# A change to a kernel

A Trainium2 kernel in Tile. Each change is traced through the code before it is run; then its result is given, and at the end why.

## The inputs

From the reference program:

~~~python
D_MODEL = 1024
BATCH = 1
SEQ = 512
DEPTH = 1
CHUNK = 64
Q_BLOCK = 128
HEAD_DIM = 64
N_RET_HEADS = 8
N_FOX_HEADS = 8
RET_WIDTH = N_RET_HEADS * HEAD_DIM
FOX_WIDTH = N_FOX_HEADS * HEAD_DIM
MIX_WIDTH = RET_WIDTH + FOX_WIDTH
N_MEM = 256
N_XATTN_HEADS = 4
XATTN_HEAD_DIM = D_MODEL // N_XATTN_HEADS
D_FF = -(-8 * D_MODEL // (3 * 256)) * 256
ROPE_BASE = 10000.0
EPS = 1e-6
NEG_INF = -1e30
IN_SIZES = (RET_WIDTH, RET_WIDTH, RET_WIDTH, RET_WIDTH, FOX_WIDTH, FOX_WIDTH, FOX_WIDTH, N_FOX_HEADS)
IN_WIDTH = sum(IN_SIZES)
D_CONV = D_MODEL
CONV_K = 3
N_HEADS = D_MODEL // HEAD_DIM
N_KV_HEADS = 4
GROUP = N_HEADS // N_KV_HEADS
D_ATTN = N_HEADS * HEAD_DIM
D_KV = N_KV_HEADS * HEAD_DIM
WINDOW = 128
BLOCK = 128
ROPE_THETA = 10000.0
D_FF_2 = 2816
N_MOD = 9
ADA_INIT = 0.5
NEG_INF_2 = -1e30
IN_SPLITS = [D_CONV, D_CONV, D_CONV, D_ATTN, D_KV, D_KV, D_MODEL, D_MODEL]
IN_OFFSETS = [int(o) for o in np.cumsum(IN_SPLITS)[:-1]]
D_IN = int(sum(IN_SPLITS))
def setup_inputs(seed=0):
    out = dict(first_inputs(seed))
    for name, value in second_inputs(seed + 1).items():
        if name != "x":
            out[name + "_2"] = value
    return out
def setup_inputs(seed=0):
    import zlib
    import numpy as np
    out = dict(_drawn_inputs(seed))
    spreads = {}
    factors = {'g_mix': 2.786,
     'g_ret_out': 6.485,
     'g_fox_q': 8.0,
     'g_fox_k': 8.0,
     'g_xattn': 8.0,
     'g_mem': 8.0,
     'g_xq': 8.0,
     'g_xk': 8.0,
     'g_ffn': 4.097,
     'b_ada_2': 3.341,
     'g_ffn1_2': 8.0,
     'g_mix_2': 3.905,
     'sinks_2': 8.0,
     'g_ffn2_2': 8.0}
    for name, (base, spread) in spreads.items():
        noise = np.random.default_rng([zlib.crc32(name.encode()), seed]).standard_normal(out[name].shape)
        drawn = base * np.exp(spread * noise) if base else spread * noise
        out[name] = __import__('jax').numpy.asarray(drawn.astype(out[name].dtype))
    for name, factor in factors.items():
        out[name] = (out[name] * factor).astype(out[name].dtype)
    return out
~~~

## The kernel

This version passes the check below. Parts that the changes do not touch are left out, as marked.

~~~python
from contextlib import ExitStack
import numpy as np
import concourse.bass as bass
import concourse.tile as tile
from concourse import mybir
F32 = mybir.dt.float32
F32R = mybir.dt.float32r
AF = mybir.ActivationFunctionType
ALU = mybir.AluOpType
T = 512
D = 1024
KD = 8
NMEM = 256
FCH = (8, 7, 7)
# ... lines 15 to 29 left out
class Stream:
    def __init__(self, kb, dma_ahead=3, split_ahead=4):
        self.kb = kb
        self.slabs, self.pieces, self.first = [], [], []
# ... lines 34 to 51 stand in the diff
        kb = self.kb
        s, k0, nk, w = self.pieces[self.n_split]
        src = self.raw[s][:, k0 * w:(k0 + nk) * w]
        n = self.n_split
        hi = kb.sb.tile([128, nk * w], F32R, tag="whi", name=f"whi{n}", bufs=self.split_ahead + 2)
        lo = kb.sb.tile([128, nk * w], F32R, tag="wlo", name=f"wlo{n}", bufs=self.split_ahead + 2)
        kb.split(hi, lo, src)
        self.split[n] = (hi.rearrange("p (k w) -> p k w", k=nk), lo.rearrange("p (k w) -> p k w", k=nk))
        self.n_split += 1
    def pump(self, upto_piece, upto_slab):
        while self.n_dma < min(len(self.slabs), upto_slab):
            self.load()
        while self.n_split < min(len(self.pieces), upto_piece):
            self.cut()
# ... lines 66 to 68 left out
    def take(self):
# ... lines 70 to 76 left out
        for p in range(p0, p1):
            _, k0, nk, _ = self.pieces[p]
            hi, lo = self.split.pop(p)
            got += [(k0 + k, hi[:, k], lo[:, k]) for k in range(nk)]
        return got
class Builder:
    GLOBAL = {"t", "ss", "R", "rc", "rcol", "ident", "bo", "ones256", "inv_d", "eps", "mhalf", "cols", "mods"}
    def __init__(self, ctx, tc, ins, out, taps=None):
        self.tc, self.nc, self.ins, self.out, self.taps = tc, tc.nc, ins, out, taps or {}
        self.sb = ctx.enter_context(tc.tile_pool(name="sb", bufs=1))
        self.acc = ctx.enter_context(tc.tile_pool(name="acc", bufs=3, space=bass.MemoryType.PSUM))
        self.ps = ctx.enter_context(tc.tile_pool(name="ps", bufs=3, space=bass.MemoryType.PSUM))
        self.pvp = ctx.enter_context(tc.tile_pool(name="pvp", bufs=2, space=bass.MemoryType.PSUM))
        self.pool = None
        self.ws = Stream(self)
# ... lines 92 to 97 stand in the diff
            self.pool = None
        if name:
            self.pool = self.tc.tile_pool(name=name, bufs=1)
            self.cur = self.pool.__enter__()
    def name(self, s):
        self.n += 1
        return f"{s}_{self.n}"
    def t(self, shape=(128, T), tag="t", bufs=5, dt=F32):
        pool = self.sb if tag in self.GLOBAL else self.cur
        return pool.tile(list(shape), dt, tag=tag, name=self.name(tag), bufs=bufs)
    def accum(self):
        return self.acc.tile([128, T], F32, tag="acc", name=self.name("acc"))
    def psum(self):
        return self.ps.tile([128, T], F32, tag="ps", name=self.name("ps"))
    def pv(self):
        return self.pvp.tile([128, T], F32, tag="pv", name=self.name("pv"))
# ... lines 114 to 116 left out
    def act(self, out, in_, func, **kw):
        self.nc.scalar.activation(out=out, in_=in_, func=func, **kw)
    def tt(self, out, a, b, op):
        self.nc.vector.tensor_tensor(out=out, in0=a, in1=b, op=op)
    def mul(self, out, a, b):
        self.tt(out, a, b, ALU.mult)
    def add(self, out, a, b):
        self.tt(out, a, b, ALU.add)
    def sub(self, out, a, b):
        self.tt(out, a, b, ALU.subtract)
    def ts(self, out, a, s1, op0):
        self.nc.vector.tensor_scalar(out=out, in0=a, scalar1=s1, scalar2=None, op0=op0)
    def stt(self, out, a, s, b, op0, op1):
        self.nc.vector.scalar_tensor_tensor(out=out, in0=a, scalar=s, in1=b, op0=op0, op1=op1)
    def mm(self, out, lhsT, rhs, start, stop):
        self.nc.tensor.matmul(out, lhsT, rhs, start=start, stop=stop)
    def mm3(self, out, lh, ll, rh, rl, start, stop):
        self.mm(out, lh, rh, start, False)
        self.mm(out, lh, rl, False, False)
        self.mm(out, ll, rh, False, stop)
    def turned(self, out, in_):
        self.nc.tensor.transpose(out, in_, self.ident)
    def split(self, hi, lo, src):
        self.act(hi, src, AF.Copy)
        self.sub(lo, src, hi.bitcast(F32))
    def scaled(self, hi, lo, x, g):
        self.act(hi, x, AF.Copy, scale=g)
        self.stt(lo, x, g, hi.bitcast(F32), ALU.mult, ALU.subtract)
    def step(self):
        while self.bg and next(self.bg[0], self) is self:
            self.bg.pop(0)
    def drain(self, left=0):
        while len(self.bg) > left:
            if next(self.bg[0], self) is self:
                self.bg.pop(0)
    def run(self, todo, steps):
        n = len(todo)
        at = {round(n * (i + 1) / (steps + 1)) for i in range(steps)}
# ... lines 155 to 161 stand in the diff
            if i + 1 in at:
                owed += 1
# ... lines 164 to 170 stand in the diff
        if order:
            ks.sort(key=lambda x: order.index(x[0]))
        todo = [
            (lambda k=k, hi=hi, lo=lo, i=i: self.mm3(ps[:, :n], hi, lo, xh[:, k], xl[:, k], i == 0, i == nk - 1))
            for i, (k, hi, lo) in enumerate(ks)
        ]
        def finish():
# ... lines 178 to 184 stand in the diff
    def halves(self, units, between=lambda sl: None, steps=3):
        self.ws.hold(len(units))
        got = [(self.accum(), self.ws.take()) for _ in units]
        for sl in (slice(0, T // 2), slice(T // 2, T)):
            for (xh, xl, nk, evac), (ps, ks) in zip(units, got):
                self.run([
                    (lambda k=k, hi=hi, lo=lo, i=i: self.mm3(ps[:, sl], hi, lo, xh[:, k, sl], xl[:, k, sl], i == 0, i == nk - 1))
                    for i, (k, hi, lo) in enumerate(ks)
                ], steps)
# ... lines 194 to 202 stand in the diff
            for k, hi, lo in ks:
                k += k0
                self.mm(o, xh[:, k, s], hi, k == 0 and b % 2 == 0, False)
                self.mm(o, xh[:, k, s], lo, False, False)
# ... lines 207 to 228 stand in the diff
        self.nc.gpsimd.tensor_tensor(out=r[:, :nb], in0=c[:, :nb], in1=self.mhalf[:, :nb], op=ALU.pow)
        return r
    def rstd_rows(self, r, n, out=None):
        pr = self.psum()
        for b in range(n // 128):
            self.turned(pr[:, 128 * b:128 * b + 128], r[:, b:b + 1].to_broadcast([128, 128]))
# ... lines 235 to 240 stand in the diff
        self.act(y, l, AF.Exp, scale=-0.5)
        self.stt(l, ms, EPS, y, ALU.add, ALU.mult)
        self.mul(l, l, y)
        self.stt(y, l, -3.0, y, ALU.add, ALU.mult)
        return y
# ... lines 246 to 260 stand in the diff
        at = KD * len(COLS)
        for n, w in EXTRA:
# ... lines 263 to 269 stand in the diff
        self.xh = self.sb.tile([128, KD, T], F32R, tag="xh", name=self.name("xh"), bufs=1)
        self.xl = self.sb.tile([128, KD, T], F32R, tag="xl", name=self.name("xl"), bufs=1)
    def big(self):
        h = self.sb.tile([128, KD, T], F32R, tag="bigh", name=self.name("bigh"), bufs=1)
        l = self.sb.tile([128, KD, T], F32R, tag="bigl", name=self.name("bigl"), bufs=1)
        return h, l
    def rope(self, ps, c, s, hi, lo, scale=None):
# ... lines 277 to 285 left out
        else:
            self.scaled(hi, lo, a, scale)
    def retention(self, g, qk, v, dec, z):
        qh, ql, kh, kl = qk
        vh, vl = v
        pv = [self.pv() for _ in range(2)]
        pend = []
        def weighted():
            e, j, ph, pl, n = pend.pop(0)
# ... lines 295 to 339 stand in the diff
        for e in range(2):
            b = slice(64 * e, 64 * e + 64)
            self.split(hi[b], lo[b], pv[e][b])
    def fox(self, g, qk, v, mh, ml):
        qh, ql, kh, kl = qk
        vh, vl = v
        pv = [self.pv() for _ in range(2)]
        pend = []
        probs = {}
        def weighted():
            e, qp, kp, th, tl = pend.pop(0)
            for jj in range(2):
                j = 2 * kp + jj
                late = j == 2 * qp + 1
# ... lines 354 to 436 stand in the diff
        gfox = self.t((128, 2), "gfox", 1)
        self.ts(gfox[:, 0:1], self.g["g_fox_q"], 0.5 / 8, ALU.mult)
        self.ts(gfox[:, 1:2], self.g["g_fox_k"], -0.5, ALU.mult)
        rcol = self.rstd_cols(ss)
        self.rstd_rows(rcol, T, R)
        tmp = sb.tile([128, KD, T], F32, tag="resid", name="mixtmp", bufs=1)
        rc, rs, zs = tmp[:, 0], tmp[:, 1], tmp[:, 4:8]
        nc.gpsimd.dma_start(rc, ins["c_rope1"][0])
        nc.gpsimd.dma_start(rs, ins["c_rope1"][1])
# ... lines 446 to 455 stand in the diff
        def part(v, g):
            c = slice(128 * (g % 2), 128 * (g % 2) + 128)
            return v[0][:, :, c], v[1][:, :, c]
        def gate(ps, n):
            a, c, e = self.t(), self.t(), self.t()
            self.mul(a, ps, R)
            self.ts(c, a, -80.0, ALU.max)
            self.act(e, c, AF.Exp, scale=-1.0)
            self.act(c, e, AF.Ln, bias=1.0)
            self.act(c, c, AF.Exp, scale=-1.0)
            self.stt(e, e, 1.0, c, ALU.add, ALU.mult)
            self.stt(e, e, -2.0, c, ALU.add, ALU.mult)
            self.mul(a, a, e)
            self.drain(0)
            self.stt(a, a, -1.0, zs[:, n], ALU.mult, ALU.mult)
# ... lines 471 to 476 stand in the diff
                self.mm3(zff[:8], wffh[:, k], wffl[:, k], xh[:, k], xl[:, k], k == 0, k == KD - 1)
            f = [self.t()[:8] for _ in range(3)]
            self.mul(f[0], zff[:8], R[:8])
            self.act(f[1], f[0], AF.Abs, bias=bf)
            self.act(f[1], f[1], AF.Exp, scale=-1.0)
            self.act(f[1], f[1], AF.Ln, bias=1.0)
            nc.vector.tensor_scalar(out=f[0], in0=f[0], scalar1=bf, scalar2=0.0, op0=ALU.add, op1=ALU.min)
            self.sub(f[1], f[1], f[0])
            nc.vector.memset(f[2], 1.0)
            nc.vector.tensor_tensor_scan(out=f[0], data0=f[2], data1=f[1], initial=0.0, op0=ALU.mult, op1=ALU.add)
            self.fcum = self.t(tag="fcum", bufs=1, dt=F32R)
            fz = self.t()
            nc.vector.memset(fz, 0.0)
            nc.vector.tensor_copy(self.fcum, fz)
            for o in (0, 64):
                self.act(self.fcum[o:o + 8], f[0], AF.Copy)
                self.sub(f[2], f[0], self.fcum[o:o + 8].bitcast(F32))
# ... lines 494 to 508 stand in the diff
            filler(*(("v", 1), ("g", 0), ("g", 1), ("v", 2))[g])
            if g == 2:
                forget()
            self.bg.append(self.retention(g, qk, part(vs[g // 2], g), dec, zs[:, g]))
        for g in range(4):
            self.drain(1)
            qk = qk_tiles()
            def evac(ps, n):
                raw = self.t(tag="raw2", bufs=2)
# ... lines 518 to 523 stand in the diff
            self.unit(xh, xl, KD, lambda ps: evac(ps, 1))
            if g < 3:
                filler(*(("g", 2), ("v", 3), ("g", 3))[g])
            self.bg.append(self.fox(g, qk, part(vs[2 + g // 2], g), mh[:, 4 + g], ml[:, 4 + g]))
        self.x = None
        nx = self.t(tag="ss", bufs=2)
# ... lines 530 to 535 left out
        def add(ps, m):
            if self.x is None:
                self.x = sb.tile([128, KD, T], F32, tag="resid", name="x1", bufs=1)
                self.new_xg()
            self.add(self.x[:, m], ps, xs[m])
            fetch(m + 2)
        def tail(m):
            self.tail_xg(m, nx, "g_xattn")
# ... lines 544 to 549 left out
    def tail_xg(self, m, ss, g):
        self.xg(self.x[:, m], m, self.g[g][:, m:m + 1])
        self.squares(ss, self.x[:, m], m)
    def plus(self, ps, m, sl=slice(0, T)):
        self.add(self.x[:, m, sl], ps, self.x[:, m, sl])
    def out_proj(self, h, l, late, add, tail, start=lambda: None, side=lambda: None):
        def evac(ps, m):
# ... lines 557 to 562 stand in the diff
        self.drain()
        start()
        for f in rest:
            f()
        self.ws.hold(0)
        for m in range(3, KD):
            self.unit(h, l, KD, lambda ps: evac(ps, m))
            if m == 3:
                side()
    def memory(self):
        nc, ins, g = self.nc, self.ins, self.g
# ... lines 574 to 589 left out
    def xattn(self, ss):
# ... lines 591 to 593 left out
        self.ts(gq, g["g_xq"], -0.5 / 16, ALU.mult)
        self.ts(gk, g["g_xk"], -0.5, ALU.mult)
        def normed(raws, n, gain, his, los):
            sq, s2 = self.t(), self.t()
# ... lines 598 to 609 stand in the diff
            return raw
        keys, vals = [], []
        for h in range(4):
            raws = [raw_unit(mh, ml, mR, NMEM) for _ in range(2)]
            kh = self.t((128, 2, NMEM), "xkh", 4, F32R)
            kl = self.t((128, 2, NMEM), "xkl", 4, F32R)
            normed(raws, NMEM, gk, [kh[:, 0], kh[:, 1]], [kl[:, 0], kl[:, 1]])
            keys.append((kh, kl))
# ... lines 618 to 622 left out
        R = self.t(tag="R", bufs=2)
        self.rstd_rows(self.rstd_cols(ss), T, R)
        oh, ol = self.big()
        def head(h, qh, ql):
            kh, kl = keys[h]
            vh, vl = vals[h]
            probs = []
            for bp in range(2):
# ... lines 631 to 636 left out
                nm = self.t((128, 4), "xnm", 4)
# ... lines 638 to 661 left out
        for h in range(4):
            self.drain(1)
# ... lines 664 to 669 left out
        ss = self.t(tag="ss", bufs=2)
        self.out_proj(oh, ol, 2, self.plus, lambda m: self.tail_xg(m, ss, "g_ffn"))
        return ss
    def ffn(self, R, add, tail, done=None):
        xh, xl = self.xh, self.xl
# ... lines 675 to 711 left out
    def ada(self):
        nc, ins = self.nc, self.ins
# ... lines 714 to 725 left out
        self.sh, self.gt, self.sc = [], [], []
        for i in range(3):
            sh, sc, gt = (mods[:, KD * (3 * i + j):KD * (3 * i + j) + KD] for j in range(3))
            self.stt(sc, sc, 1.0, self.g[("g_ffn1_2", "g_mix_2", "g_ffn2_2")[i]], ALU.add, ALU.mult)
            if i != 1:
                self.ts(gt, gt, 0.5, ALU.mult)
            self.sh.append(sh)
            self.sc.append(sc)
            self.gt.append(gt)
# ... lines 735 to 747 stand in the diff
        return add
    def window(self, p, qh, ql, k, v, oh, ol):
        kt = p // 4
        kh, kl = k[kt]
        vh, vl = v
        heads = [(2 * kt + e) * 4 + p % 4 for e in range(2)]
        pv = [self.pv() for _ in range(2)]
        probs = {}
        pend = []
        def weighted():
            e, kp, th, tl = pend.pop(0)
            for jj in range(2):
                j = kp + 2 * jj
                n = 256 if j < 3 else 128
# ... lines 762 to 825 stand in the diff
        xh, xl = self.xh, self.xl
        rc, rs = self.t(tag="rc2", bufs=1), self.t(tag="rs2", bufs=1)
        nc.gpsimd.dma_start(rc, ins["c_rope2"][0])
        nc.gpsimd.dma_start(rs, ins["c_rope2"][1])
        self.wmask = self.t((128, 256), "wmask", 1)
        nc.gpsimd.dma_start(self.wmask, ins["c_wmask"])
        self.nsink = self.t((128, 16), "nsink", 1)
        self.ts(self.nsink, self.g["sinks"], -1.0, ALU.mult)
        ch, cl = self.big()
        for i in range(KD):
# ... lines 836 to 839 left out
            def first(ps, sl):
# ... lines 841 to 871 left out
        for p in range(KD):
            self.drain(1)
# ... lines 874 to 880 left out
        self.drain()
# ... lines 882 to 889 left out
        ss, tail = self.squares_tail()
        add = self.gated(1)
        mh, ml = self.xh, self.xl
        def evac(ps, sl, m):
            add(ps[:, sl], m, sl)
            tail(m, sl)
        for m in range(5):
            self.unit(mh, ml, KD, lambda ps: evac(ps, slice(0, T), m))
        self.halves([(mh, ml, KD, lambda ps, sl, m=m: evac(ps, sl, m)) for m in range(5, KD)],
                    lambda sl: self.modulated(ss, 2, sl))
    def squares_tail(self):
        ss = self.t(tag="ss", bufs=2)
        return ss, lambda m, sl: self.squares(ss[:, sl], self.x[:, m, sl], m)
    def plan(self):
# ... lines 904 to 910 stand in the diff
        def ffn(gate, g0, up, u0, down):
            f0 = 0
            for c, n in enumerate(FCH):
# ... lines 914 to 941 left out
    def everything(self, upto=9):
        self.plan()
        self.phase("mix1")
        ss = self.block1_mix()
        self.tap("x1", self.x)
        if upto == 1:
            return self.phase()
        ss = self.xattn(ss)
        self.tap("x2", self.x)
# ... lines 951 to 961 stand in the diff
        n2, tail = self.squares_tail()
        self.ffn(None, self.gated(0), tail, lambda sl: self.modulated(n2, 1, sl))
        self.tap("x4", self.x)
        if upto == 4:
            return self.phase()
        self.phase("mix2")
        self.block2_mix()
        self.tap("x5", self.x)
# ... lines 970 to 983 stand in the diff
    f = {k: np.asarray(v) for k, v in inputs.items()}
    a = {}
    def cols(v):
        return np.ascontiguousarray(v.reshape(-1, 128).T)
# ... lines 988 to 999 left out
    extra = {
# ... lines 1001 to 1008 left out
        "sinks": np.tile(f["sinks_2"].reshape(1, 16), (128, 1)),
# ... lines 1010 to 1027 left out
        k0 = 0
        for c, nk in enumerate(FCH):
# ... lines 1030 to 1034 left out
    heads = [(2 * (p // 4) + e) * 4 + p % 4 for p in range(KD) for e in range(2)]
# ... lines 1036 to 1047 left out
    bo = np.zeros((128, 128), np.float32)
# ... lines 1049 to 1056 left out
    dec = np.zeros((8, 128, T), np.float32)
# ... lines 1058 to 1061 left out
        dec[h] = np.where(t // 64 >= s // 64, d, 0.0) / 8.0
# ... lines 1063 to 1068 left out
    sel = np.zeros((128, 8), np.float32)
# ... lines 1070 to 1078 left out
    ins = {
        k[3:]: nc.dram_tensor(k, v.shape, mybir.dt.from_np(v.dtype), kind="ExternalInput").ap()
        for k, v in arrays.items()
    }
# ... lines 1083 to 1089 left out
~~~

## The check

Each version is built for the chip and then run in the instruction-level simulator with its race detector on. The run must end, and the outputs must be finite and agree with the reference within bounds. A version can fail by a data race, a semaphore race, a deadlock, NaN or inf, wrong values, a read of memory that it has not written, or a refusal by the build. The simulator fills memory that was never written with NaN and refuses most reads of bytes that still belong to an earlier tile. Tile gives a tile its slot at its first write; tiles of one tag take their slots in the order in which the code first writes them, while other ready work may be reordered; a deadlock over slots is found when the kernel is built. The race detector takes semaphore waits and drains, with what follows from them, as order. Queue order serves between TensorE's matmuls and transposes, except in the row-tile case below; on another engine it does not order a compute instruction's write after an earlier compute instruction's read, whatever the distance. It also counts as data races, when nothing orders them, two engines on one PSUM bank and 32-partition quadrant, reads included; two matmuls from different row tiles of one tiling mode into one bank and quadrant; and two Pool instructions in which different Q7 cores both read or both write the same 16 partitions, the cores being counted from each operand's start partition. A wait on an engine's compute instruction covers its earlier compute instructions. Most reads of SBUF or PSUM bytes last written under another tensor's name are refused, padding included.

## Change 1, to the kernel above

~~~diff
--- before.py
+++ after.py
@@ -34,18 +34,21 @@
         self.raw, self.split = {}, {}
         self.n_dma = self.n_split = self.n_use = 0
         self.limit = 1 << 30
+        self.before_load = lambda: None
         self.dma_ahead, self.split_ahead = dma_ahead, split_ahead
-    def add(self, ap, nk, w):
+    def add(self, ap, nk, w, fine=False):
         s = len(self.slabs)
-        self.slabs.append((ap, nk * w))
+        self.slabs.append((ap, nk * w, w if fine else nk * w))
         self.first.append(len(self.pieces))
-        step = 512 // w
+        step = 1 if fine else 512 // w
         for k0 in range(0, nk, step):
             self.pieces.append((s, k0, min(step, nk - k0), w))
     def load(self):
-        ap, cols = self.slabs[self.n_dma]
+        ap, cols, step = self.slabs[self.n_dma]
         t = self.kb.sb.tile([128, cols], F32, tag="raw", name=f"raw{self.n_dma}", bufs=self.dma_ahead)
-        self.kb.nc.sync.dma_start(t, ap)
+        for c in range(0, cols, step):
+            self.before_load()
+            self.kb.nc.sync.dma_start(t[:, c:c + step], ap[:, c:c + step])
         self.raw[self.n_dma] = t
         self.n_dma += 1
     def cut(self):
@@ -92,6 +95,7 @@
         self.deferred = []
         self.bg = []
         self.n = 0
+        self.steps = 4
     def phase(self, name=None):
         if self.pool is not None:
             self.pool.__exit__(None, None, None)
@@ -155,7 +159,7 @@
         owed = 0
         for i, f in enumerate(todo):
             f()
-            if i + 1 == (n + 1) // 2:
+            if i + 1 == max(1, min(n, round(n * 0.3))):
                 later, self.deferred = self.deferred, []
                 for g in later:
                     g()
@@ -164,7 +168,7 @@
             if owed and not self.deferred:
                 self.step()
                 owed -= 1
-    def unit(self, xh, xl, nk, evac, order=None, late=0, steps=3):
+    def unit(self, xh, xl, nk, evac, order=None, late=0, steps=None):
         n = xh.shape[-1]
         ps = self.accum()
         ks = self.ws.take()
@@ -178,7 +182,7 @@
             for f in todo[nk - late:]:
                 f()
             evac(ps)
-        self.run(todo[:nk - late], steps)
+        self.run(todo[:nk - late], steps or self.steps)
         if late:
             return finish
         evac(ps)
@@ -194,9 +198,9 @@
                 evac(ps, sl)
             between(sl)
         self.ws.hold(0)
-    def unit_tm(self, xh, xl, nblk, evac, steps=4):
+    def unit_tm(self, xh, xl, nblk, evac, first=False):
         w = 256
-        pss = [self.accum() for _ in range(nblk // 2)]
+        pss = [self.pv() if first else self.accum() for _ in range(nblk // 2)]
         def part(b, k0, ks):
             o = pss[b // 2][:, (b % 2) * w:(b % 2) * w + w]
             s = slice(128 * b, 128 * b + 128)
@@ -207,22 +211,32 @@
                 self.mm(o, xl[:, k, s], hi, False, k == KD - 1 and b % 2 == 1)
         for h in range(2):
             ks = self.ws.take()
-            self.run([lambda b=b: part(b, 4 * h, ks) for b in range(nblk)], steps // 2)
+            if first:
+                for k in ks:
+                    for b in range(nblk):
+                        part(b, 4 * h, [k])
+                continue
+            self.run([lambda b=b: part(b, 4 * h, ks) for b in range(nblk)], self.steps // 2)
         for b in range(nblk):
             evac(b, pss[b // 2][:, (b % 2) * w:(b % 2) * w + w])
     def squares(self, ss, x, k):
         n = x.shape[-1]
         if k == 0:
             self.act(ss, x, AF.Square)
+            return
+        q = self.t()[:, :n]
+        self.act(q, x, AF.Square)
+        if k == KD - 1:
+            self.last = q
         else:
-            q = self.t()[:, :n]
-            self.act(q, x, AF.Square)
             self.add(ss, ss, q)
     def rstd_cols(self, ss):
         nb = ss.shape[-1] // 128
         pm = self.psum()
         for b in range(nb):
-            self.mm(pm[:, b:b + 1], ss[:, 128 * b:128 * b + 128], self.inv_d, True, True)
+            s = slice(128 * b, 128 * b + 128)
+            self.mm(pm[:, b:b + 1], ss[:, s], self.inv_d, True, False)
+            self.mm(pm[:, b:b + 1], self.last[:, s], self.inv_d, False, True)
         c = self.t((128, 4), tag="rc", bufs=2)
         r = self.t((128, 4), tag="rcol", bufs=3)
         self.ts(c[:, :nb], pm[:, :nb], EPS, ALU.add)
@@ -235,6 +249,15 @@
         if out is not None:
             self.act(out[:, :n], pr[:, :n], AF.Copy)
         return pr
+    def parts(self, sq, n=T):
+        hi, lo = self.t(dt=F32R)[:, :n], self.t(dt=F32R)[:, :n]
+        self.split(hi, lo, sq)
+        return hi, lo
+    def mean(self, w, hi, lo, n=T):
+        ms = self.psum()[:, :n]
+        self.mm(ms, w, hi, True, False)
+        self.mm(ms, w, lo, False, True)
+        return ms
     def newton(self, ms, n=T):
         l, y = self.t()[:, :n], self.t()[:, :n]
         self.act(l, ms, AF.Ln, bias=self.eps)
@@ -246,15 +269,18 @@
     def consts(self):
         nc, ins = self.nc, self.ins
         self.ident = self.t((128, 128), "ident", 1)
-        self.bo = self.t((128, 128), "bo", 1)
-        self.ones256 = self.t((128, 128), "ones256", 1)
+        self.bo = self.t((128, 128), "bo", 1, F32R)
+        self.ones256 = self.t((128, 128), "ones256", 1, F32R)
+        bo = self.t((128, 128), "t")
+        ones = self.t((128, 128), "t")
         self.inv_d = self.t((128, 1), "inv_d", 1)
         self.eps = self.t((128, 1), "eps", 1)
         self.mhalf = self.t((128, 4), "mhalf", 1)
         nc.vector.memset(self.inv_d, 1.0 / D)
         nc.vector.memset(self.eps, EPS)
         nc.vector.memset(self.mhalf, -0.5)
-        nc.vector.memset(self.ones256, 1.0 / 256)
+        nc.vector.memset(ones, 1.0 / 256)
+        nc.vector.tensor_copy(self.ones256, ones)
         self.cols = self.t((128, NCOL), "cols", 1)
         nc.sync.dma_start(self.cols, ins["cols"])
         self.g = {g: self.cols[:, KD * i:KD * i + KD] for i, g in enumerate(COLS)}
@@ -263,7 +289,8 @@
             self.g[n] = self.cols[:, at:at + w]
             at += w
         nc.gpsimd.dma_start(self.ident, ins["c_ident"])
-        nc.gpsimd.dma_start(self.bo, ins["c_bo"])
+        nc.gpsimd.dma_start(bo, ins["c_bo"])
+        nc.gpsimd.tensor_copy(self.bo, bo)
     def xg(self, x, k, g):
         self.scaled(self.xh[:, k], self.xl[:, k], x, g)
     def new_xg(self):
@@ -295,45 +322,36 @@
             self.mm3(pv[e][:, T - n:], vh[:, j], vl[:, j], ph[:, :n], pl[:, :n], j == 0, j == 3)
         for j in range(4):
             n = T - 128 * j
-            pss = []
             for e in range(2):
                 b = slice(64 * e, 64 * e + 64)
                 ps = self.psum()
                 s = slice(128 * j, 128 * j + 128)
                 self.mm3(ps[:, :n], kh[b, s], kl[b, s], qh[b, 128 * j:], ql[b, 128 * j:], True, True)
-                pss.append(ps)
-            while pend:
-                weighted()
-            for e in range(2):
+                if len(pend) > 2:
+                    weighted()
                 pf = self.t()
-                self.mul(pf[:, :n], pss[e][:, :n], dec[e][:, :n])
-                ph = self.t(tag="ph", bufs=3, dt=F32R)
-                pl = self.t(tag="pl", bufs=3, dt=F32R)
+                self.mul(pf[:, :n], ps[:, :n], dec[e][:, :n])
+                ph = self.t(tag="ph", bufs=4, dt=F32R)
+                pl = self.t(tag="pl", bufs=4, dt=F32R)
                 self.split(ph[:, :n], pl[:, :n], pf[:, :n])
                 pend.append((e, j, ph, pl, n))
-            yield
+                yield
         while pend:
             weighted()
-        ret = self.t(tag="raw2", bufs=2)
+            yield
+        xc = self.t(tag="raw2", bufs=2)
         for e in range(2):
             b = slice(64 * e, 64 * e + 64)
-            self.act(ret[b], pv[e][b], AF.Copy)
+            self.act(xc[b], pv[e][b], AF.Copy)
+        sq = self.t(tag="sq2", bufs=2)
+        self.act(sq, xc, AF.Square)
+        sq = self.parts(sq)
         yield
-        m = self.psum()
-        self.mm(m, self.bo, ret, True, True)
-        xc = self.t(tag="sq2", bufs=2)
-        self.sub(xc, ret, m)
-        sq = self.t()
-        self.act(sq, xc, AF.Square)
-        yield
-        va = self.psum()
-        self.mm(va, self.bo, sq, True, True)
+        va = self.mean(self.bo, *sq)
         c = self.newton(va)
         self.stt(z, xc, self.gret[:, g:g + 1], c, ALU.mult, ALU.mult)
     def fox_norm(self, raw, sq, gcol, hi, lo):
-        ms = self.psum()
-        self.mm(ms, self.bo, sq, True, True)
-        c = self.newton(ms)
+        c = self.newton(self.mean(self.bo, *sq))
         self.stt(c, raw, gcol, c, ALU.mult, ALU.mult)
         self.split(hi, lo, c)
     def head_out(self, pv, hi, lo):
@@ -354,83 +372,82 @@
                 o = pv[e][:, 256 * qp + 128 * late:256 * qp + 256]
                 w = slice(256 * jj, 256 * jj + 256 - 128 * late)
                 self.mm3(o, vh[:, j], vl[:, j], th[:, w], tl[:, w], j == 0, late)
-        def scores(i):
+        def scores(i, e):
             n = 128 * (i + 1)
-            pss = []
+            h = 2 * g + e
+            b = slice(64 * e, 64 * e + 64)
+            ps = self.psum()[:, :n]
+            self.mm(ps, self.sel[b, h:h + 1].to_broadcast([64, 128]), self.fcum[b, :n], True, False)
+            s = slice(128 * i, 128 * i + 128)
+            self.mm3(ps, qh[b, s], ql[b, s], kh[b, :n], kl[b, :n], False, True)
+            if len(pend) > 2:
+                weighted()
+            p = self.t((128, n), tag=f"pr{e}{i}", bufs=1)
+            probs[e, i] = p
+            nm = self.t((128, 2), tag="nm", bufs=6)
+            self.nc.vector.tensor_tensor_reduce(
+                out=p, in0=ps, in1=self.cmask[:, T - n:], scale=1.0, scalar=3e38,
+                op0=ALU.add, op1=ALU.min, accum_out=nm[:, 0:1])
+            self.act(p, p, AF.Exp, scale=-1.0, bias=nm[:, 0:1], accum_out=nm[:, 1:2])
+            self.nc.vector.reciprocal(out=nm[:, 1:2], in_=nm[:, 1:2])
+            self.ts(p, p, nm[:, 1:2], ALU.mult)
+        def turn(qp, kp, e):
+            n = 512 if kp < qp else 384
+            tp = self.psum()
+            for jj in range(2):
+                for ii in range(2):
+                    if kp == qp and jj > ii:
+                        continue
+                    o = 256 * jj + 128 * ii - 128 * (kp == qp and jj == 1)
+                    s = slice(128 * (2 * kp + jj), 128 * (2 * kp + jj) + 128)
+                    self.turned(tp[:, o:o + 128], probs[e, 2 * qp + ii][:, s])
+            if len(pend) > 2:
+                weighted()
+            th = self.t(tag="ph", bufs=4, dt=F32R)
+            tl = self.t(tag="pl", bufs=4, dt=F32R)
+            self.split(th[:, :n], tl[:, :n], tp[:, :n])
+            pend.append((e, qp, kp, th, tl))
+        for f, *a in ((scores, 0), (scores, 1), (scores, 2), (scores, 3), (turn, 0, 0), (turn, 1, 0), (turn, 1, 1)):
+            if f == turn and a == [1, 0]:
+                yield
             for e in range(2):
-                h = 2 * g + e
-                b = slice(64 * e, 64 * e + 64)
-                ps = self.psum()[:, :n]
-                self.mm(ps, self.sel[b, h:h + 1].to_broadcast([64, 128]), self.fcum[b, :n], True, False)
-                s = slice(128 * i, 128 * i + 128)
-                self.mm3(ps, qh[b, s], ql[b, s], kh[b, :n], kl[b, :n], False, True)
-                pss.append(ps)
-            while pend:
-                weighted()
-            for e in range(2):
-                p = self.t(tag=f"pr{e}", bufs=3)
-                probs[e, i] = p
-                nm = self.t((128, 2), tag="nm", bufs=8)
-                self.nc.vector.tensor_tensor_reduce(
-                    out=p[:, :n], in0=pss[e], in1=self.cmask[:, T - n:], scale=1.0, scalar=3e38,
-                    op0=ALU.add, op1=ALU.min, accum_out=nm[:, 0:1])
-                self.act(p[:, :n], p[:, :n], AF.Exp, scale=-1.0, bias=nm[:, 0:1], accum_out=nm[:, 1:2])
-                self.nc.vector.reciprocal(out=nm[:, 1:2], in_=nm[:, 1:2])
-                self.ts(p[:, :n], p[:, :n], nm[:, 1:2], ALU.mult)
-        def turn(qp, kp):
-            n = 512 if kp < qp else 384
-            tps = []
-            for e in range(2):
-                tp = self.psum()
-                for jj in range(2):
-                    for ii in range(2):
-                        if kp == qp and jj > ii:
-                            continue
-                        o = 256 * jj + 128 * ii - 128 * (kp == qp and jj == 1)
-                        s = slice(128 * (2 * kp + jj), 128 * (2 * kp + jj) + 128)
-                        self.turned(tp[:, o:o + 128], probs[e, 2 * qp + ii][:, s])
-                tps.append(tp)
-            while pend:
-                weighted()
-            for e in range(2):
-                th = self.t(tag="ph", bufs=3, dt=F32R)
-                tl = self.t(tag="pl", bufs=3, dt=F32R)
-                self.split(th[:, :n], tl[:, :n], tps[e][:, :n])
-                pend.append((e, qp, kp, th, tl))
-        for f, *a in ((scores, 0), (scores, 1), (scores, 2), (turn, 0, 0), (scores, 3), (turn, 1, 0), (turn, 1, 1)):
-            f(*a)
-            yield
+                f(*a, e)
+                yield
         while pend:
             weighted()
-        yield
+            yield
         self.head_out(pv, mh, ml)
     def block1_mix(self):
         nc, ins, sb = self.nc, self.ins, self.sb
         nc.scalar.preload_act_table_set("natural_log_exp_and_others")
         x0 = sb.tile([128, KD, T], F32, tag="resid", name="x0", bufs=1)
-        for k in range(KD):
-            nc.scalar.dma_start(x0[:, k], ins["xT"][:, k])
         self.consts()
+        ks = iter(range(KD))
+        def load_x():
+            for k in ks:
+                nc.sync.dma_start(x0[:, k], ins["xT"][:, k])
+                return
+        self.ws.before_load = load_x
+        self.ws.pump(0, 2)
+        self.ws.before_load = lambda: None
         ss = self.t(tag="ss", bufs=2)
         R = self.t(tag="R", bufs=2)
         self.new_xg()
         xh, xl = self.xh, self.xl
         for k in range(KD):
-            if k % 2 == 0:
-                self.ws.pump(min(6, k + 2), 3)
+            self.ws.pump(min(6, k + 1), 3)
             self.xg(x0[:, k], k, self.g["g_mix"][:, k:k + 1])
         for k in range(KD):
             self.squares(ss, x0[:, k], k)
         wff = self.t((128, KD, 8), "wff", 1)
         wffh = self.t((128, KD, 8), "wffh", 1, F32R)
         wffl = self.t((128, KD, 8), "wffl", 1, F32R)
-        nc.gpsimd.dma_start(wff, ins["w_ff"])
+        nc.sync.dma_start(wff, ins["w_ff"])
         self.cmask = self.t(tag="cmask", bufs=1)
-        nc.gpsimd.dma_start(self.cmask, ins["c_cmask"])
+        nc.sync.dma_start(self.cmask, ins["c_cmask"])
         self.sel = self.t((128, 8), "sel", 1, F32R)
         sel32 = self.t((128, 8), "sel32", 1)
-        nc.gpsimd.dma_start(sel32, ins["c_sel"])
-        nc.vector.tensor_copy(self.sel, sel32)
+        nc.sync.dma_start(sel32, ins["c_sel"])
         bf = self.g["b_forget"][:8]
         self.gret = self.t((128, 4), "gret", 1)
         self.ts(self.gret, self.g["g_ret"], -0.5, ALU.mult)
@@ -446,10 +463,20 @@
         self.mul(rc, rc, R)
         self.mul(rs, rs, R)
         mh, ml = self.big()
-        def values():
+        def values(centred, first=False):
             h = self.t((128, 4, 256), "vh", 2, F32R)
             l = self.t((128, 4, 256), "vl", 2, F32R)
-            self.unit_tm(xh, xl, 4, lambda b, ps: self.scaled(h[:, b], l[:, b], ps, rcol[:, b:b + 1]))
+            def evac(b, ps):
+                r = rcol[:, b:b + 1]
+                if not centred:
+                    return self.scaled(h[:, b], l[:, b], ps, r)
+                v = self.t()[:, :256].rearrange("p (h d) -> p h d", h=4)
+                m = self.t((128, 4), tag="nm", bufs=6)
+                self.act(v, ps.rearrange("p (h d) -> p h d", h=4), AF.Copy, scale=r)
+                nc.vector.tensor_reduce(out=m, in_=v, op=ALU.add, axis=mybir.AxisListType.X)
+                self.stt(v, m.rearrange("p (h o) -> p h o", o=1).to_broadcast([128, 4, 64]), -1.0 / 64, v, ALU.mult, ALU.add)
+                self.split(h[:, b], l[:, b], v.rearrange("p h d -> p (h d)"))
+            self.unit_tm(xh, xl, 4, evac, first=first)
             return h, l
         def qk_tiles():
             return [self.t(tag=n, bufs=2, dt=F32R) for n in ("qh", "ql", "kh", "kl")]
@@ -471,6 +498,7 @@
             self.split(mh[:, n], ml[:, n], a)
         vs = {}
         def forget():
+            nc.vector.tensor_copy(self.sel, sel32)
             self.split(wffh, wffl, wff)
             zff = self.accum()
             for k in range(KD):
@@ -494,15 +522,15 @@
                 self.act(self.fcum[o + 32:o + 40], f[2], AF.Copy)
         def filler(kind, n):
             if kind == "v":
-                vs[n] = values()
+                vs[n] = values(n < 2)
             else:
                 self.unit(xh, xl, KD, lambda ps: gate(ps, n))
-        vs[0] = values()
+        vs[0] = values(True, True)
         for g in range(4):
             self.drain(1)
-            dec = [tmp[:, 2], tmp[:, 3]] if g % 2 == 0 else [self.t(tag="pr0", bufs=3), self.t(tag="pr1", bufs=3)]
+            dec = [tmp[:, 2], tmp[:, 3]] if g % 2 == 0 else [self.t(tag="pr03", bufs=1), self.t(tag="pr13", bufs=1)]
             for e in range(2):
-                nc.gpsimd.dma_start(dec[e], ins["c_decay"][2 * g + e])
+                (nc.gpsimd if g % 2 == 0 else nc.sync).dma_start(dec[e], ins["c_decay"][2 * g + e])
             qk = qk_tiles()
             self.unit(xh, xl, KD, lambda ps: self.rope(ps, rc, rs, qk[0], qk[1]))
             self.unit(xh, xl, KD, lambda ps: self.rope(ps, rc, rs, qk[2], qk[3]))
@@ -518,6 +546,7 @@
                 self.mul(raw, ps, R)
                 sq = self.t(tag="sq2", bufs=2)
                 self.act(sq, raw, AF.Square)
+                sq = self.parts(sq)
                 hi, lo = qk[2 * n:2 * n + 2]
                 self.deferred.append(lambda: self.fox_norm(raw, sq, gfox[:, n:n + 1], hi, lo))
             self.unit(xh, xl, KD, lambda ps: evac(ps, 0))
@@ -557,6 +586,7 @@
             add(ps, m)
             tail(m)
         rest = []
+        self.drain(1)
         self.ws.hold(3)
         for m in range(3):
             rest.append(self.unit(h, l, KD, lambda ps, m=m: evac(ps, m), order=list(range(KD)), late=late, steps=4))
@@ -598,12 +628,13 @@
             self.act(sq[:, :n], raws[0][:, :n], AF.Square)
             self.act(s2[:, :n], raws[1][:, :n], AF.Square)
             self.add(sq[:, :n], sq[:, :n], s2[:, :n])
-            ms = self.psum()
-            self.mm(ms[:, :n], self.ones256, sq[:, :n], True, True)
-            c = self.newton(ms[:, :n], n)
-            for i in range(2):
-                self.stt(raws[i][:, :n], raws[i][:, :n], gain[:, i:i + 1], c, ALU.mult, ALU.mult)
-                self.split(his[i][:, :n], los[i][:, :n], raws[i][:, :n])
+            sq = self.parts(sq[:, :n], n)
+            def rest():
+                c = self.newton(self.mean(self.ones256, *sq, n), n)
+                for i in range(2):
+                    self.stt(raws[i][:, :n], raws[i][:, :n], gain[:, i:i + 1], c, ALU.mult, ALU.mult)
+                    self.split(his[i][:, :n], los[i][:, :n], raws[i][:, :n])
+            self.deferred.append(rest)
         def raw_unit(xh, xl, r, n):
             raw = self.t(tag="xraw", bufs=3)
             self.unit(xh, xl, KD, lambda ps: self.mul(raw[:, :n], ps[:, :n], r))
@@ -735,13 +766,21 @@
     def modulated(self, ss, i, sl):
         if sl.start == 0:
             self.new_xg()
-        pr = self.rstd_rows(self.rstd_cols(ss[:, sl]), sl.stop - sl.start)[:, :sl.stop - sl.start]
+        n = sl.stop - sl.start
+        R = self.t((128, n), tag="R", bufs=2)
+        pr = self.rstd_rows(self.rstd_cols(ss[:, sl]), n, R)[:, :n]
         for k in range(KD):
-            t = self.t()[:, :sl.stop - sl.start]
-            self.stt(t, self.x[:, k, sl], self.sc[i][:, k:k + 1], pr, ALU.mult, ALU.mult)
-            sh = self.sh[i][:, k:k + 1]
-            self.act(self.xh[:, k, sl], t, AF.Identity, bias=sh)
-            self.stt(self.xl[:, k, sl], t, sh, self.xh[:, k, sl].bitcast(F32), ALU.add, ALU.subtract)
+            t = self.t()[:, :n]
+            sh, sc = self.sh[i][:, k:k + 1], self.sc[i][:, k:k + 1]
+            hi, lo = self.xh[:, k, sl], self.xl[:, k, sl]
+            if k in (2, 5, 7):
+                self.nc.gpsimd.tensor_tensor(out=t, in0=self.x[:, k, sl], in1=R, op=ALU.mult)
+                self.nc.gpsimd.tensor_scalar(out=t, in0=t, scalar1=sc, scalar2=sh, op0=ALU.mult, op1=ALU.add)
+                self.split(hi, lo, t)
+            else:
+                self.stt(t, self.x[:, k, sl], sc, pr, ALU.mult, ALU.mult)
+                self.act(hi, t, AF.Identity, bias=sh)
+                self.stt(lo, t, sh, hi.bitcast(F32), ALU.add, ALU.subtract)
     def gated(self, i):
         def add(ps, m, sl):
             self.stt(self.x[:, m, sl], ps, self.gt[i][:, m:m + 1], self.x[:, m, sl], ALU.mult, ALU.add)
@@ -762,64 +801,57 @@
                 w = slice(256 * jj, 256 * jj + n)
                 c = slice(128 * kt, 128 * kt + 128)
                 self.mm3(pv[e][:, 128 * j:128 * j + n], vh[:, j, c], vl[:, j, c], th[:, w], tl[:, w], j == 0, j == 3)
-        def scores(qp):
-            pss = []
-            for e in range(2):
-                b = slice(64 * e, 64 * e + 64)
-                ps = self.psum().rearrange("p (b m) -> p b m", b=2)
-                for i in range(2):
-                    q0 = 128 * (2 * qp + i)
-                    k0 = max(0, q0 - 128)
-                    s, m = slice(q0, q0 + 128), slice(k0, q0 + 128)
-                    self.mm3(ps[:, i, k0 - q0 + 128:], qh[b, s], ql[b, s], kh[b, m], kl[b, m], True, True)
-                pss.append(ps)
-            while pend:
+        def scores(qp, e):
+            b = slice(64 * e, 64 * e + 64)
+            ps = self.psum().rearrange("p (b m) -> p b m", b=2)
+            for i in range(2):
+                q0 = 128 * (2 * qp + i)
+                k0 = max(0, q0 - 128)
+                s, m = slice(q0, q0 + 128), slice(k0, q0 + 128)
+                self.mm3(ps[:, i, k0 - q0 + 128:], qh[b, s], ql[b, s], kh[b, m], kl[b, m], True, True)
+            if len(pend) > 1:
                 weighted()
             los = [128 if qp == 0 and i == 0 else 0 for i in range(2)]
+            a = self.t((128, 2, 256), f"wp{e}", 2)
+            probs[e, qp] = a
+            nm = self.t((128, 6), "wnm", 6)
+            for i, lo in enumerate(los):
+                self.nc.vector.tensor_tensor_reduce(
+                    out=a[:, i, lo:], in0=ps[:, i, lo:], in1=self.wmask[:, lo:], scale=1.0, scalar=3e38,
+                    op0=ALU.add, op1=ALU.min, accum_out=nm[:, i:i + 1])
+            h = heads[e]
+            self.ts(nm[:, 0:2], nm[:, 0:2], self.nsink[:, h:h + 1], ALU.min)
+            for i, lo in enumerate(los):
+                self.act(a[:, i, lo:], a[:, i, lo:], AF.Exp, scale=-1.0, bias=nm[:, i:i + 1],
+                         accum_out=nm[:, 2 + i:3 + i])
+            self.act(nm[:, 4:6], nm[:, 0:2], AF.Exp, bias=self.g["sinks"][:, h:h + 1])
+            self.add(nm[:, 2:4], nm[:, 2:4], nm[:, 4:6])
+            self.nc.vector.reciprocal(out=nm[:, 2:4], in_=nm[:, 2:4])
+            for i, lo in enumerate(los):
+                self.ts(a[:, i, lo:], a[:, i, lo:], nm[:, 2 + i:3 + i], ALU.mult)
+        def turn(kp, e):
+            n = 512 if kp == 0 else 384
+            tp = self.psum()
+            for jj in range(2):
+                j = kp + 2 * jj
+                for q in (j, j + 1):
+                    if q > 3:
+                        continue
+                    o = 256 * jj + 128 * (q - j)
+                    s = slice(128, 256) if q == j else slice(0, 128)
+                    self.turned(tp[:, o:o + 128], probs[e, q // 2][:, q % 2, s])
+            if len(pend) > 1:
+                weighted()
+            th, tl = self.t(tag="wth", bufs=2, dt=F32R), self.t(tag="wtl", bufs=2, dt=F32R)
+            self.split(th[:, :n], tl[:, :n], tp[:, :n])
+            pend.append((e, kp, th, tl))
+        for f, a in ((scores, 0), (scores, 1), (turn, 0), (turn, 1)):
             for e in range(2):
-                a = self.t((128, 2, 256), f"wp{e}", 2)
-                probs[e, qp] = a
-                nm = self.t((128, 6), "wnm", 6)
-                for i, lo in enumerate(los):
-                    self.nc.vector.tensor_tensor_reduce(
-                        out=a[:, i, lo:], in0=pss[e][:, i, lo:], in1=self.wmask[:, lo:], scale=1.0, scalar=3e38,
-                        op0=ALU.add, op1=ALU.min, accum_out=nm[:, i:i + 1])
-                h = heads[e]
-                self.ts(nm[:, 0:2], nm[:, 0:2], self.nsink[:, h:h + 1], ALU.min)
-                for i, lo in enumerate(los):
-                    self.act(a[:, i, lo:], a[:, i, lo:], AF.Exp, scale=-1.0, bias=nm[:, i:i + 1],
-                             accum_out=nm[:, 2 + i:3 + i])
-                self.act(nm[:, 4:6], nm[:, 0:2], AF.Exp, bias=self.g["sinks"][:, h:h + 1])
-                self.add(nm[:, 2:4], nm[:, 2:4], nm[:, 4:6])
-                self.nc.vector.reciprocal(out=nm[:, 2:4], in_=nm[:, 2:4])
-                for i, lo in enumerate(los):
-                    self.ts(a[:, i, lo:], a[:, i, lo:], nm[:, 2 + i:3 + i], ALU.mult)
-        def turn(kp):
-            n = 512 if kp == 0 else 384
-            tps = []
-            for e in range(2):
-                tp = self.psum()
-                for jj in range(2):
-                    j = kp + 2 * jj
-                    for q in (j, j + 1):
-                        if q > 3:
-                            continue
-                        o = 256 * jj + 128 * (q - j)
-                        s = slice(128, 256) if q == j else slice(0, 128)
-                        self.turned(tp[:, o:o + 128], probs[e, q // 2][:, q % 2, s])
-                tps.append(tp)
-            while pend:
-                weighted()
-            for e in range(2):
-                th, tl = self.t(tag="wth", bufs=2, dt=F32R), self.t(tag="wtl", bufs=2, dt=F32R)
-                self.split(th[:, :n], tl[:, :n], tps[e][:, :n])
-                pend.append((e, kp, th, tl))
-        for f, a in ((scores, 0), (scores, 1), (turn, 0), (turn, 1)):
-            f(a)
-            yield
+                f(a, e)
+                yield
         while pend:
             weighted()
-        yield
+            yield
         self.head_out(pv, oh[:, p], ol[:, p])
     def block2_mix(self):
         nc, ins = self.nc, self.ins
@@ -904,7 +936,7 @@
         ins, add = self.ins, self.ws.add
         for w in range(28):
             v = w in (0, 1, 4, 5, 14, 15, 21, 22)
-            add(ins["w_mix"][w], 4 if v else 8, 256 if v else 128)
+            add(ins["w_mix"][w], 4 if v else 8, 256 if v else 128, w < 2)
         def some(name, *which, tm=False):
             for w in which:
                 add(ins[name][w], 4 if tm else 8, 256 if tm else 128)
@@ -951,11 +983,13 @@
         if upto == 2:
             return self.phase()
         self.phase("ffn")
+        self.steps = 1
         R = self.t(tag="R", bufs=2)
         self.rstd_rows(self.rstd_cols(ss), T, R)
         self.bg.append(self.ada())
         n1, tail = self.squares_tail()
         self.ffn(R, self.plus, tail, lambda sl: (self.drain(), self.modulated(n1, 0, sl)))
+        self.steps = 4
         self.tap("x3", self.x)
         if upto == 3:
             return self.phase()
@@ -970,14 +1004,22 @@
         if upto == 5:
             return self.phase()
         self.phase("ffn2_2")
-        n3, tail = self.squares_tail()
+        n3 = self.t(tag="ss", bufs=2)
+        y = []
+        def tail(m, sl):
+            if not y:
+                y.append(self.sb.tile([128, KD, T], F32, tag="xh", name="y", bufs=1))
+            self.squares(n3[:, sl], self.x[:, m, sl], m)
+            self.act(y[0][:, m, sl], self.x[:, m, sl], AF.Copy, scale=self.g["g_final_2"][:, m:m + 1])
         def end(sl):
             n = sl.stop - sl.start
-            pr = self.rstd_rows(self.rstd_cols(n3[:, sl]), n)
-            for k in range(KD):
-                y = self.t(tag="y", bufs=4)
-                self.stt(y[:, :n], self.x[:, k, sl], self.g["g_final_2"][:, k:k + 1], pr[:, :n], ALU.mult, ALU.mult)
-                self.nc.sync.dma_start(self.out[:, k, sl], y[:, :n])
+            R = self.t((128, n), tag="R", bufs=2)
+            pr = self.rstd_rows(self.rstd_cols(n3[:, sl]), n, R)[:, :n]
+            for k0, k1 in ((0, 2), (5, 8), (2, 5)):
+                for k in range(k0, k1):
+                    e, r = (self.nc.gpsimd, R) if sl.start == 0 or k > 4 else (self.nc.vector, pr)
+                    e.tensor_tensor(out=y[0][:, k, sl], in0=y[0][:, k, sl], in1=r, op=ALU.mult)
+                self.nc.sync.dma_start(self.out[:, k0:k1, sl], y[0][:, k0:k1, sl])
         self.ffn(None, self.gated(2), tail, end)
         self.phase()
 def _layout(inputs):
~~~

### Trace

1. The hunks, in order.
   - Stream: the `fine` flag gives one-k pieces and 256-column DMAs, and adds `before_load`.
   - Builder and `run`: adds `self.steps`; deferred work moves from half of a unit to 0.3 of it.
   - `unit_tm`: `first=True` uses the two `pv` banks, k outermost.
   - `squares`/`rstd_cols`: the k=7 square stays in a "t" tile, `self.last`, and enters by a second matmul.
   - `parts`/`mean`: F32R hi/lo in tag "t"; `bo` and `ones256` become F32R.
   - Retention: one head per yield, ph/pl at 4 slots, no mean subtraction. `values` centres v instead.
   - Fox and window: one head per yield; fox gets tags `pr{e}{i}`.
   - `block1_mix`: x, wff, cmask and sel32 loads move to sync; the sel copy moves into `forget`.
   - `out_proj`: adds `drain(1)`. `normed` becomes deferred.
   - `modulated`: k in (2,5,7) goes to Pool with an SBUF `R`. The end uses `y` in tag "xh".

2. Are all x0 columns loaded? `pump(0, 2)` loads slabs 0 and 1, each 4*256 columns in steps of 256, so 4+4 = 8 calls of `before_load`, with k = 0..7. The hook is then cleared. Pieces 0-3 and 4-7 belong to these slabs. `pump(min(6, k + 1), 3)` cuts pieces 0..5 for k=0..5, filling `whi`'s six slots exactly. Could a later cut block? A seventh piece waits for piece 0, whose readers need only pieces 0-3 and xh. The body of `take` is left out, but cutting further ahead makes no cycle by itself.

3. `unit_tm(first)`: 2 `pv` tiles from 2 slots. For k=0 the order is b=0 (start), b=1 (no start), b=2 (start), b=3. The Trainium skill's PSUM page says that a starting matmul clears the bits of the whole bank, and that one without it overwrites where they are clear. Thus b=1 overwrites its own columns and nothing restarts the bank at k=1..7. `values` finishes before the first retention takes `pv`.

4. `rstd_cols`: column b gets ss with start, then `last` without. Column b+1's start clears bits, not data, after column b is complete. In halves, `last` has 256 columns and is read with local slices just after m=7 of the same half. In block 1 it is read before any other "t" user.

5. Does `last` starve the "t" tag? From block 1's `out_proj` it lives through the key units of `xattn` until `rstd_cols(ss)`. Four slots remain. `normed` uses sq, s2, hi, lo, and s2 dies at the add. `rest` uses hi, lo, then l, y after the mean matmuls. Peak is five, with slots taken from a free pool. The lines of `memory` are left out, so its own call of `squares` cannot be followed.

6. "t" in retention: hi, lo live across a yield. If `gate` runs then, a, c, e make five. `self.drain(0)` comes after `self.mul(a, a, e)`, the last read of e, and c is dead too, so newton's l, y find slots. A fox `evac` adds hi, lo (four), and its newton starts after its mean has read them. `forget` needs f[0..2] and fz; the gate before it at g=2 has emptied `bg`. Rope's middle lines are left out.

7. Is q or k read before a deferred norm writes it? `run` steps only under `if owed and not self.deferred`. `drain(1)` leaves the newest generator alone, whose norm is the one pending. The new `drain(1)` in `out_proj` finishes only the older one; the first unit, with n at least 6, then runs `deferred` at round(1.8)=2. The three `xraw` slots suffice: the third raw is written by an evac after `rest`. The closure in fox's `evac` sees the rebound `sq`, a pair, which `*sq` unpacks.

8. Retention pend: at 3 entries one is popped, then one added, so 3 live in 4 ph/pl slots. Window: popped at 2, so 2 live in 2 wth slots. Fox: same as retention. Order within each e is kept, so j==0 still starts the bank first and fox's qp=1 start comes after qp=0's writes. The extra slots cost 2*2048 bytes, while the pr tags fall from 12288 to 10240, so growth is about 2 KiB.

9. `pr03` and `pr13` as decay tiles: g=1 and g=3, both (128,512), bufs 1. At g=3 all of retention 1 has been emitted, by `self.drain(0)` in the gate at g=2, so the DMA waits only on earlier work. Fox 0's `scores(3, e)` waits on retention 3, which finished before fox 0 becomes `bg[0]`. Even g reuses tmp[:, 2:4] after retention g-2, likewise drained.

10. Is the centring equal to the removed subtraction? Output is a weighted sum of v over positions, so subtracting each v's mean over its 64 channels removes the output's mean. Only `n < 2` is centred, and retention reads vs[0], vs[1]. `v` is [128,4,64], `m` [128,4], reduced on X; the broadcast times -1/64 plus v is right. `nm` is sized to four columns. It closes as the same arithmetic.

11. `self.sel` is now written in `forget` at g==2; its reader is fox, later. bo goes gpsimd DMA, Pool copy to F32R; mean's operands are all F32R.

12. `modulated`: Pool reads x, R, sc, sh and t, all in SBUF, with R filled by `rstd_rows`' ACT copy of `pr`. The Trainium skill's PSUM page bars Pool from PSUM; none of these is there. All start at partition 0, so each Q7 core keeps its own 16 partitions. ACT's copy and DVE's reads of `pr` share one PSUM tile, which the framework tracks by bank. The new xh waits for matmuls, in `block2_mix` the second-half ones, which need no "t" tile, so the five "t" slots filling up makes no cycle.

13. The end: `y` takes xh's slot at the first `tail`. The body of `ffn` is left out; the tail squares the finished x, which puts it in the last down pass, after the gate and up reads. For the first half, m=0..7 have written y[:, :, 0:256] before `end`; Pool multiplies all eight, and the ranges (0,2), (5,8), (2,5) cover 0..7. In the second half DVE takes k<=4 with `pr`, one PSUM input, and Pool takes 5..7 with R. The second half's writes touch disjoint columns from the first half's output DMA.

14. `self.steps = 1` slows `ada`; what it leaves is emptied by `self.drain()` before `modulated(n1, 0, sl)`. Lines of `ada` are not printed, and three `acc` tiles are held at that drain; nothing printed shows it asking for a fourth.

15. Weighing: no printed line yields a fault. The riskiest new access is the long-lived `self.last` in the five-slot "t" tag, closed by `self.add(sq[:, :n], sq[:, :n], s2[:, :n])` freeing s2 and by the mean freeing hi and lo before newton. The slot counts around rope, `memory` and `ada` remain the residual risk. A pass is forecast.

Verdict before the run: it passes the check (chance of passing: 80 in 100).

### Result

The version passed the check.

## Why change 1 passed

A near version was refused by the build:

~~~text
ValueError: I-8099: Engine Pool is invalid for TensorScalarPtr instruction. Must be DVE. A scalar_tensor_tensor runs only on the Vector engine (DVE), and the compiler refuses the program. Use nc.vector.scalar_tensor_tensor
  line 742, in ffn: self.halves([(hh, hl, n, lambda ps, sl, m=m: out(ps, sl, m)) for m in range(whole, KD)], done)
  line 199, in halves: between(sl)
  line 987, in <lambda>: self.ffn(R, self.plus, tail, lambda sl: (self.drain(), self.modulated(n1, 0, sl)))
  line 775, in modulated: e.scalar_tensor_tensor(
~~~

From that version to this one (the hunks that bear on the fault; one other is left out):

~~~diff
--- before.py
+++ after.py
@@ -772,10 +772,14 @@
         for k in range(KD):
             t = self.t()[:, :n]
-            e, r = (self.nc.gpsimd, R) if k % 2 == 1 else (self.nc.vector, pr)
-            e.scalar_tensor_tensor(
-                out=t, in0=self.x[:, k, sl], scalar=self.sc[i][:, k:k + 1], in1=r, op0=ALU.mult, op1=ALU.mult)
-            sh = self.sh[i][:, k:k + 1]
-            self.act(self.xh[:, k, sl], t, AF.Identity, bias=sh)
-            self.stt(self.xl[:, k, sl], t, sh, self.xh[:, k, sl].bitcast(F32), ALU.add, ALU.subtract)
+            sh, sc = self.sh[i][:, k:k + 1], self.sc[i][:, k:k + 1]
+            hi, lo = self.xh[:, k, sl], self.xl[:, k, sl]
+            if k in (2, 5, 7):
+                self.nc.gpsimd.tensor_tensor(out=t, in0=self.x[:, k, sl], in1=R, op=ALU.mult)
+                self.nc.gpsimd.tensor_scalar(out=t, in0=t, scalar1=sc, scalar2=sh, op0=ALU.mult, op1=ALU.add)
+                self.split(hi, lo, t)
+            else:
+                self.stt(t, self.x[:, k, sl], sc, pr, ALU.mult, ALU.mult)
+                self.act(hi, t, AF.Identity, bias=sh)
+                self.stt(lo, t, sh, hi.bitcast(F32), ALU.add, ALU.subtract)
     def gated(self, i):
         def add(ps, m, sl):
@@ -1000,18 +1005,19 @@
             return self.phase()
         self.phase("ffn2_2")
-        n3, tail = self.squares_tail()
+        n3 = self.t(tag="ss", bufs=2)
         y = []
+        def tail(m, sl):
+            if not y:
+                y.append(self.sb.tile([128, KD, T], F32, tag="xh", name="y", bufs=1))
+            self.squares(n3[:, sl], self.x[:, m, sl], m)
+            self.act(y[0][:, m, sl], self.x[:, m, sl], AF.Copy, scale=self.g["g_final_2"][:, m:m + 1])
         def end(sl):
             n = sl.stop - sl.start
             R = self.t((128, n), tag="R", bufs=2)
             pr = self.rstd_rows(self.rstd_cols(n3[:, sl]), n, R)[:, :n]
-            if not y:
-                y.append(self.sb.tile([128, KD, T], F32, tag="xh", name="y", bufs=1))
             for k0, k1 in ((0, 2), (5, 8), (2, 5)):
                 for k in range(k0, k1):
                     e, r = (self.nc.gpsimd, R) if sl.start == 0 or k > 4 else (self.nc.vector, pr)
-                    e.scalar_tensor_tensor(
-                        out=y[0][:, k, sl], in0=self.x[:, k, sl], scalar=self.g["g_final_2"][:, k:k + 1],
-                        in1=r, op0=ALU.mult, op1=ALU.mult)
+                    e.tensor_tensor(out=y[0][:, k, sl], in0=y[0][:, k, sl], in1=r, op=ALU.mult)
                 self.nc.sync.dma_start(self.out[:, k0:k1, sl], y[0][:, k0:k1, sl])
         self.ffn(None, self.gated(2), tail, end)
~~~

The riskiest spot is the work that `modulated` and `end` hand to Pool. The near version called `e.scalar_tensor_tensor(` with `e` set to `self.nc.gpsimd` for odd k. The build stopped at that call inside `modulated`: "Must be DVE. A scalar_tensor_tensor runs only on the Vector engine (DVE)". That rule comes from the message. Its `end` made the same kind of call on Pool, though the build stopped before reaching it.

In these two functions this version keeps Pool to two plain forms. For k in (2, 5, 7), `self.nc.gpsimd.tensor_tensor(` multiplies x by R, and `self.nc.gpsimd.tensor_scalar(` applies sc and sh. The other five k use `self.stt`, which is `nc.vector`. The gain that `end` applied moves into `tail`, as `self.act(y[0][:, m, sl], self.x[:, m, sl], AF.Copy, scale=...)`, so only a `tensor_tensor` by R or pr remains in `end`.

The operands are legal too. The Trainium skill's PSUM page bars GpSimd from PSUM, and Pool reads R, the SBUF copy that `rstd_rows` makes, while `pr` stays with the Vector engine. (x*R)*sc + sh equals x*sc*R + sh, so the values agree to rounding.

On a chip. No chip run of this version is shown, and a pass in the simulator leaves that open.

The trace in hindsight. The forecast was right. Step 12 decided it on memory: x, R, sc, sh and t are all in SBUF. It checked operand placement and Q7 partitions but never asked whether Pool accepts the instruction form, which is what the near version broke; step 13 likewise. Steps 2, 5, 6, 13 and 14 rested on left-out lines (`take`, `memory`, rope, `ffn`, `ada`). The pass settles, for the build and simulator, the doubts on "t" slots and on `ada`. The weighing named `self.last` as riskiest; the printed run points at Pool's instructions instead.

To carry over. When elementwise work moves to Pool, check the instruction form as well as the operand memory: `scalar_tensor_tensor` is refused there, while this version's `tensor_tensor` and `tensor_scalar` with SBUF operands built and passed.
